# A change to a kernel

A Trainium2 kernel in Tile for eight cores. Each change is traced through the code before it is run; then its result is given, and at the end why.

## The inputs

From the reference program:

~~~python
D_MODEL = 1024
BATCH = 1
SEQ = 2048
DEPTH = 1
D_MIX = D_MODEL
D_LRU = D_MIX // 2
LRU_HEADS = 8
LRU_HEAD_DIM = D_LRU // LRU_HEADS
LRU_CONV = 4
LRU_C = 8.0
D_POOL = D_MIX - D_LRU
POOL_WINDOWS = (2, 4, 8, 16)
POOL_GROUPS = len(POOL_WINDOWS)
POOL_GROUP_DIM = D_POOL // POOL_GROUPS
D_IN = 2 * D_LRU + D_POOL
D_FF = 3 * D_MODEL
FFN_CONV = 3
D_PLE = 256
EPS = 1e-6
kernel_name = 'hybrid_rglru_pool_block'
_drawn_inputs = setup_float32
def setup_float32(seed: int = 0) -> dict:
    key = jax.random.key(0)
    ks = jax.random.split(key, 26)
    f32 = jnp.float32
    def nrm(k, shape, fan_in):
        return jax.random.normal(k, shape, f32) * (fan_in ** -0.5)
    def gain(k, shape):
        return 1.0 + 0.05 * jax.random.normal(k, shape, f32)
    def small(k, shape):
        return 0.02 * jax.random.normal(k, shape, f32)
    a_target = jax.random.uniform(ks[9], (DEPTH, D_LRU), f32, 0.9, 0.999)
    base = a_target ** (1.0 / LRU_C)
    lam = jnp.log(base) - jnp.log1p(-base)
    return {
        'x': jax.random.normal(ks[0], (BATCH, SEQ, D_MODEL), f32),
        'p': jax.random.normal(ks[1], (DEPTH, BATCH, SEQ, D_PLE), f32),
        'g_mix': gain(ks[2], (DEPTH, D_MODEL)),
        'w_in': nrm(ks[3], (DEPTH, D_MODEL, D_IN), D_MODEL),
        'w_conv_lru': nrm(ks[4], (DEPTH, LRU_CONV, D_LRU), LRU_CONV),
        'b_conv_lru': small(ks[5], (DEPTH, D_LRU)),
        'w_a': nrm(ks[6], (DEPTH, LRU_HEADS, LRU_HEAD_DIM, LRU_HEAD_DIM), LRU_HEAD_DIM),
        'b_a': small(ks[7], (DEPTH, D_LRU)),
        'w_x': nrm(ks[8], (DEPTH, LRU_HEADS, LRU_HEAD_DIM, LRU_HEAD_DIM), LRU_HEAD_DIM),
        'b_x': small(ks[10], (DEPTH, D_LRU)),
        'lam': lam,
        'w_pool': nrm(ks[11], (DEPTH, POOL_GROUPS, POOL_GROUP_DIM, POOL_GROUP_DIM), POOL_GROUP_DIM),
        'b_pool': small(ks[12], (DEPTH, D_POOL)),
        'pool_scale': gain(ks[13], (DEPTH, D_POOL)),
        'w_out': nrm(ks[14], (DEPTH, D_MIX, D_MODEL), D_MIX),
        'g_ffn': gain(ks[15], (DEPTH, D_MODEL)),
        'w_up': nrm(ks[16], (DEPTH, D_MODEL, 2 * D_FF), D_MODEL),
        'w_conv_ffn': nrm(ks[17], (DEPTH, FFN_CONV, 2 * D_FF), FFN_CONV),
        'b_conv_ffn': small(ks[18], (DEPTH, 2 * D_FF)),
        'w_down': nrm(ks[19], (DEPTH, D_FF, D_MODEL), D_FF),
        'g_ple': gain(ks[20], (DEPTH, D_MODEL)),
        'w_ple_gate': nrm(ks[21], (DEPTH, D_MODEL, D_MODEL), D_MODEL),
        'b_ple_gate': small(ks[22], (DEPTH, D_MODEL)),
        'w_ple_proj': nrm(ks[23], (DEPTH, D_PLE, D_MODEL), D_PLE),
        'g_final': gain(ks[24], (D_MODEL,)),
    }
def setup_float32(seed=0):
    import zlib
    import numpy as np
    out = dict(_drawn_inputs(seed))
    spreads = {}
    factors = {'b_a': 36.713,
     'b_x': 28.019,
     'b_pool': 4.837,
     'b_conv_ffn': 4.577,
     'g_ple': 8.0,
     'b_ple_gate': 47.963}
    for name, (base, spread) in spreads.items():
        noise = np.random.default_rng([zlib.crc32(name.encode()), seed]).standard_normal(out[name].shape)
        drawn = base * np.exp(spread * noise) if base else spread * noise
        out[name] = __import__('jax').numpy.asarray(drawn.astype(out[name].dtype))
    for name, factor in factors.items():
        out[name] = (out[name] * factor).astype(out[name].dtype)
    return out
def setup_inputs():
    return {k: jnp.asarray(v).astype(jnp.bfloat16) for k, v in setup_float32(0).items()}
~~~

## The kernel

This version passes the check below.

~~~python
from contextlib import ExitStack
import numpy as np
from concourse import bass, mybir
from concourse.libnrt import (PhysicalAddress, get_dma_mask_from_physical,
                              logical_to_physical_core_id)
from concourse.masks import make_identity
AF = mybir.ActivationFunctionType
ALU = mybir.AluOpType
F32 = mybir.dt.float32
BF16 = mybir.dt.bfloat16
ET = mybir.EngineType
ALL = ("core_a", "core_b", "hbm")
P = 128
D = 1024
T = 256
HF = 2
J = T + HF
HX = 18
NX = T + HX
W = 512
KD = D // P
FF = 3072
NP = FF // P
EPS = 1e-6
GROUPS = [list(range(8))]
WINDOWS = (2, 4, 8, 16)
def input_shard_spec():
    return {"p": (None, None, ALL, None)}
def _core_tables():
    t = np.zeros((8, 64 + 64 + 80), np.float32)
    for c in range(8):
        t[c, 0] = 1.0 if c > 0 else 0.0
        m = np.array([1.0 if r < c else 0.0 for r in range(8)], np.float32)
        t[c, 8:40] = np.tile(m, 4)
        t[c, 40:72] = np.tile(1.0 - m, 4)
        for g, w in enumerate(WINDOWS):
            for j in range(HX):
                tok = c * T - HF + j
                t[c, 80 + g * HX + j] = w / min(max(tok, 0) + 1, w)
    return t
def kernel(tc, ins, outs):
    nc = tc.nc
    out = outs[0]
    x = ins["x"]
    act = nc.scalar.activation
    dve = nc.vector
    pool = nc.gpsimd
    mm = nc.tensor.matmul
    pid = nc.sync.partition_id()
    tab_np = _core_tables()
    NT = tab_np.shape[1]
    tab_d = nc.inline_tensor(tab_np, name="core_tab")
    with ExitStack() as es:
        cst = es.enter_context(tc.sbuf_pool(name="cst", bufs=1))
        wp = es.enter_context(tc.sbuf_pool(name="wp", bufs=7))
        wd = es.enter_context(tc.sbuf_pool(name="wd", bufs=6))
        es.enter_context(tc.manual_schedule(engines={ET.PE, ET.SP}))
        ps = es.enter_context(tc.psum_pool(name="ps", bufs=8))
        front = ExitStack()
        front.enter_context(tc.manual_schedule(engines={ET.Activation, ET.DVE, ET.Pool}))
        def bank(name, dt=F32):
            return ps.tile([P, W if dt == F32 else 2 * W], dt, name=name, tag="bk")
        def wchunk(src2d, c, name, parts=1):
            t = wp.tile([P, KD, W], BF16, name=name, tag="w")
            n = W // parts
            for h in range(parts):
                nc.sync.dma_start(
                    out=t[:, :, h * n:(h + 1) * n],
                    in_=src2d[:, c * W + h * n:c * W + (h + 1) * n].rearrange("(k p) f -> p k f", p=P))
            return t
        xo = cst.tile([P, 2, D], BF16, name="xo")
        xh = cst.tile([P, D], BF16, name="xh")
        tab = cst.tile([P, NT], F32, name="tab")
        wab = cst.tile([P, 2, 4, P], BF16, name="wab")
        stA = cst.tile([P, P], BF16, name="stA")
        stB = cst.tile([P, P], BF16, name="stB")
        warm = cst.tile([P, W], BF16, name="warm")
        eps = cst.tile([P, 1], F32, name="eps")
        dve.memset(eps[:], EPS)
        dum = cst.tile([P, 1], F32, name="dum")
        act(dum[:], eps[:], AF.Exp)
        dve.memset(warm[:], 0.0)
        dve.memset(stA[:], 0.0)
        dve.memset(xh[:], 0.0)
        dve.memset(wab[:], 0.0)
        ident = cst.tile([P, P], BF16, name="ident")
        make_identity(nc, ident[:])
        every = cst.tile([P, 8, 8], F32, name="every")
        exch = ExitStack()
        xcc = exch.enter_context(tc.collective(replica_groups=GROUPS, shared_outs=[every[:]], sems=1))
        for a in range(2):
            nc.sync.dma_start(out=xo[:, a, :], in_=x[0, bass.ds(pid * T + a * P, P), :])
        hoff = (pid + 7) % 8 * T + (T - HX)
        nc.sync.dma_start(out=xh[:HX], in_=x[0, bass.ds(hoff, HX), :])
        w_in = ins["w_in"][0]
        nc.sync.dma_start(
            out=tab[:], in_=tab_d[bass.ds(pid, 1), :].partition_broadcast(P))
        w_lru = wchunk(w_in, 0, "w_lru", 2)
        def rows_of(names, t):
            r, at = 0, {}
            for k, eng in names:
                ap = ins[k][0]
                ap = ap.rearrange("k c -> (k c)") if len(ap.shape) == 2 else ap
                m = ap.shape[0] // P
                eng.dma_start(out=t[r:r + m, :], in_=ap.rearrange("(r c) -> r c", c=P))
                at[k] = r
                r += m
            return at, r
        stL = cst.tile([4, P], BF16, name="stL")
        nc.scalar.dma_start(out=stL[:], in_=ins["lam"][0].rearrange("(r c) -> r c", c=P))
        atA, nA = rows_of((("g_mix", nc.scalar), ("w_conv_lru", nc.scalar), ("b_conv_lru", pool),
                           ("b_a", pool), ("b_x", pool)), stA)
        for q, nm in enumerate(("w_a", "w_x")):
            wv = ins[nm][0].rearrange("(c two) i j -> two i c j", two=2)
            for h in range(2):
                pool.dma_start(out=wab[h * 64:(h + 1) * 64, q, :, h * 64:(h + 1) * 64], in_=wv[h])
        mhalf = cst.tile([P, 2], F32, name="mhalf")
        dve.memset(mhalf[:], -0.5)
        mean1 = cst.tile([P, P], BF16, name="mean1")
        dve.memset(mean1[:], 1.0 / D)
        wps = bank("wps")
        for i in range(8):
            mm(wps[:], warm[:, :P], warm[:], start=True, stop=True)
        w_pl = wchunk(w_in, 2, "w_pl")
        atB, nB = rows_of([(k, nc.sync) for k in ("b_pool", "pool_scale", "g_ffn", "g_ple")], stB)
        wpool = cst.tile([P, 4, P], BF16, name="wpool")
        nc.sync.dma_start(out=wpool[:], in_=ins["w_pool"][0].rearrange("g c d -> c g d"))
        w_gt = wchunk(w_in, 1, "w_gt")
        w_out = [wchunk(ins["w_out"][0], c, f"w_out{c}") for c in (0, 1)]
        stf = cst.tile([96, 2, P], BF16, name="stf")
        wcf = ins["w_conv_ffn"][0].rearrange("k (r c) -> (k r) c", c=P)
        nc.sync.dma_start(out=stf[0:96, 0, :], in_=wcf[0:96])
        nc.sync.dma_start(out=stf[0:48, 1, :], in_=wcf[96:144])
        nc.sync.dma_start(out=stf[48:96, 1, :], in_=ins["b_conv_ffn"][0].rearrange("(r c) -> r c", c=P))
        ptok = cst.tile([P, 2, 256], BF16, name="ptok")
        wproj = cst.tile([P, 2, D], BF16, name="wproj")
        def transpose_cols(src, n, name):
            pst = bank("pst", BF16)
            nc.tensor.transpose(pst[:, :n], src, ident[:n, :n])
            t = cst.tile([P, n], F32, name=name)
            dve.tensor_copy(t[:], pst[:, :n])
            return t
        mxs = ExitStack()
        mx = mxs.enter_context(tc.sbuf_pool(name="mx", bufs=1))
        stat = cst.tile([P, 8], F32, name="stat")
        lamT = transpose_cols(stL[:], 4, "lamT")
        for i in range(9):
            mm(wps[:], warm[:, :P], warm[:], start=True, stop=True)
        sm = cst.tile([P, 24, 4], F32, name="sm")
        lam = lamT[:]
        ab, e, d2, s, s2, q, sp, s4 = (sm[:, i, :] for i in range(8))
        dve.tensor_scalar(sp, lam, -1.0, 0.0, ALU.mult, ALU.max)
        act(ab, lam, AF.Abs)
        act(e, ab, AF.Exp, scale=-1.0)
        soft = [lambda: dve.tensor_scalar(d2, e, 2.0, None, ALU.add),
                lambda: dve.reciprocal(d2, d2),
                lambda: dve.tensor_tensor(s, e, d2, ALU.mult),
                lambda: dve.tensor_tensor(s2, s, s, ALU.mult),
                lambda: dve.tensor_scalar(q, s2, 1.0 / 13, None, ALU.mult)]
        for c_ in (11, 9, 7, 5, 3):
            soft.append(lambda c_=c_: dve.scalar_tensor_tensor(q, q, 1.0 / c_, s2, ALU.add, ALU.mult))
        soft += [lambda: dve.scalar_tensor_tensor(q, q, 1.0, s, ALU.add, ALU.mult),
                 lambda: dve.scalar_tensor_tensor(sp, q, 2.0, sp, ALU.mult, ALU.add),
                 lambda: dve.tensor_scalar(s4, sp, 4.0, None, ALU.mult)]
        junk = mx.tile([P, D], BF16, name="junk")
        junk2 = mx.tile([P, D], BF16, name="junk2", tag="j2")
        act(junk[:], xo[:, 0, :], AF.Square, scale=1.0 / 32, accum_out=stat[:, 0:1])
        dve.scalar_tensor_tensor(junk2[:], xo[:, 1, :], 1.0 / D, xo[:, 1, :], ALU.mult, ALU.mult,
                                 accum_out=stat[:, 1:2])
        act(junk[:, :W], xh[:, :W], AF.Square, scale=1.0 / 32, accum_out=stat[:, 2:3])
        dve.scalar_tensor_tensor(junk2[:, W:], xh[:, W:], 1.0 / D, xh[:, W:], ALU.mult, ALU.mult,
                                 accum_out=stat[:, 3:4])
        for f in soft[:5]:
            f()
        dgr = mx.tile([P, 3, P], BF16, name="dgr")
        pool.tensor_scalar(stat[:, 4:6], stat[:, 0:2], EPS, 1.0, ALU.add, ALU.mult)
        pool.tensor_tensor(stat[:, 4:6], stat[:, 4:6], mhalf[:], ALU.pow)
        pool.tensor_scalar(stat[:, 6:7], stat[:, 2:3], stat[:, 3:4], EPS, ALU.add, ALU.add)
        pool.tensor_tensor(stat[:, 6:7], stat[:, 6:7], mhalf[:, 0:1], ALU.pow)
        colA = transpose_cols(stA[:], P, "colA")
        def ca_(nm, i=0, n=1):
            return colA[:, atA[nm] + i:atA[nm] + i + n]
        for a in range(2):
            dve.tensor_scalar(dgr[:, a, :], ident[:], stat[:, 4 + a:5 + a], None, ALU.mult)
        dve.tensor_scalar(dgr[:, 2, :HX], ident[:, :HX], stat[:, 6:7], tab[:, 0:1], ALU.mult, ALU.mult)
        for f in soft[5:]:
            f()
        uT = mx.tile([P, KD, NX], BF16, name="uT", tag="uT")
        for k in range(KD):
            pt_ = bank("ptr")
            sl = slice(k * P, (k + 1) * P)
            mm(pt_[:, HX:HX + P], xo[:, 0, sl], dgr[:, 0, :], start=True, stop=True, skip_group_check=True)
            mm(pt_[:, HX + P:NX], xo[:, 1, sl], dgr[:, 1, :], start=False, stop=True, skip_group_check=True)
            mm(pt_[:, 0:HX], xh[:, sl], dgr[:, 2, :HX], start=False, stop=True, skip_group_check=True)
            if k % 2:
                dve.tensor_scalar(uT[:, k, :], pt_[:, :NX], ca_("g_mix", k), None, ALU.mult)
            else:
                act(uT[:, k, :], pt_[:, :NX], AF.Identity, scale=ca_("g_mix", k))
        half = cst.tile([P, 28], F32, name="half")
        pool.tensor_scalar(half[:], colA[:, atA["w_conv_lru"]:atA["w_conv_lru"] + 28], 0.5, 1.0, ALU.mult, ALU.mult)
        def hc(nm, i):
            o = atA[nm] - atA["w_conv_lru"] + i
            return half[:, o:o + 1]
        def inproj(w, c, lo, name):
            z = bank(name)
            for k in range(KD):
                mm(z[:, :NX - lo], w[:, k, c * P:(c + 1) * P], uT[:, k, lo:],
                   start=(k == 0), stop=(k == KD - 1))
            return z
        LZ = HX - HF - 3
        NL = NX - LZ
        NZ = NX - 1
        xc = mx.tile([P, 4, J], F32, name="xc")
        xcb = mx.tile([P, 4, J], BF16, name="xcb")
        tg = mx.tile([P, 4, 2, J], F32, name="tg")
        vv = mx.tile([P, 4, J], F32, name="vv")
        vs = mx.tile([P, 4], F32, name="vs")
        av = mx.tile([P, 4, J], F32, name="av")
        a2 = mx.tile([P, 4, J], F32, name="a2")
        tt = mx.tile([P, 4, J], F32, name="tt", tag="tt")
        hh = mx.tile([P, 4, J], F32, name="hh")
        pp = mx.tile([P, 4, J], F32, name="pp")
        zp = mx.tile([P, 4, NZ], BF16, name="zp")
        yT = mx.tile([P, KD, J], BF16, name="yT")
        mine = mx.tile([P, 4, 2], F32, name="mine")
        zero = mx.tile([P, J], F32, name="zero")
        wpa = cst.tile([P, 3, 4, P], BF16, name="wpa")
        pool.memset(zero[:], 0.0)
        def conv_act(c, z):
            act(xc[:, c, :], z[:, 3:3 + J], AF.Identity, scale=hc("w_conv_lru", 12 + c),
                bias=hc("b_conv_lru", c))
        def conv(*steps):
            for c, k in steps:
                dve.scalar_tensor_tensor(xcb[:, c, :] if k == 2 else xc[:, c, :], zs[c][:, k:k + J],
                                         hc("w_conv_lru", 4 * k + c), xc[:, c, :], ALU.mult, ALU.add)
        def mask_xc(pr):
            m = pr_(xcb, pr)[:, :, 0:HF]
            dve.tensor_scalar(m, m, tab[:, 0:1], None, ALU.mult)
        def gate(c):
            for q_, nm in enumerate(("b_a", "b_x")):
                g = bank("g")
                mm(g[:, :J], wab[:, q_, c, :], xcb[:, c, :], start=True, stop=True)
                act(tg[:, c, q_, :], g[:, :J], AF.Tanh, bias=hc(nm, c))
        def vcol(c):
            dve.scalar_tensor_tensor(vv[:, c, :], tg[:, c, 0, :], 1.0, s4[:, c:c + 1].to_broadcast([P, J]),
                                     ALU.add, ALU.mult, accum_out=vs[:, c:c + 1])
        def pr_(t, pr):
            return t[:, 2 * pr:2 * pr + 2, :]
        def gx(pr):
            return tg[:, 2 * pr:2 * pr + 2, 1, :]
        def pool_in(g):
            z = inproj(w_pl, g, 1, "zp")
            if g == 3:
                return z
            act(zp[:, g, :], z[:, :NZ], AF.Identity)
        l1 = mx.tile([P, 4, NZ], BF16, name="l1", tag="l1")
        l2 = mx.tile([P, 3, NZ], BF16, name="l2", tag="l2")
        def pool_sums(pr):
            sl = slice(2 * pr, 2 * pr + 2)
            pool.tensor_tensor(l1[:, sl, 1:], zp[:, sl, 1:], zp[:, sl, :NZ - 1], ALU.add)
            lo = max(2 * pr, 1)
            pool.tensor_tensor(l2[:, lo - 1:2 * pr + 1, 3:], l1[:, lo:2 * pr + 2, 3:],
                               l1[:, lo:2 * pr + 2, 1:NZ - 2], ALU.add)
        zs = [inproj(w_lru, c, LZ, "zl") for c in range(4)]
        for g, w in enumerate(WINDOWS):
            pool.tensor_scalar(wpa[:, 0, g, :], wpool[:, g, :], 1.0 / w, 1.0, ALU.mult, ALU.mult)
            pool.tensor_scalar(wpa[:, 1, g, :], wpool[:, g, :], -1.0, 1.0, ALU.mult, ALU.mult)
        for c in range(3):
            conv_act(c, zs[c])
        conv((0, 0), (0, 1), (1, 0), (0, 2), (1, 1))
        gate(0)
        conv((2, 0), (1, 2), (2, 1))
        conv_act(3, zs[3])
        pool_in(0)
        vcol(0)
        gate(1)
        conv((3, 0), (2, 2), (3, 1))
        vcol(1)
        conv((3, 2),)
        mask_xc(0)
        pool_in(1)
        pool_sums(0)
        gate(2)
        act(pr_(tt, 0), pr_(vv, 0), AF.Tanh)
        act(pr_(a2, 0), pr_(vv, 0), AF.Exp, scale=-2.0)
        dve.scalar_tensor_tensor(gx(0), gx(0), 1.0, pr_(xcb, 0), ALU.add, ALU.mult)
        gate(3)
        vcol(2)
        vcol(3)
        pool_in(2)
        zp3 = pool_in(3)
        act(pr_(tt, 1), pr_(vv, 1), AF.Tanh)
        act(pr_(a2, 1), pr_(vv, 1), AF.Exp, scale=-2.0)
        dve.scalar_tensor_tensor(pr_(tt, 0), pr_(a2, 0), 1.0, pr_(tt, 0), ALU.add, ALU.mult)
        mask_xc(1)
        dve.tensor_tensor(vs[:], vs[:], vv[:, :, T], ALU.subtract)
        dve.scalar_tensor_tensor(gx(1), gx(1), 1.0, pr_(xcb, 1), ALU.add, ALU.mult)
        dve.tensor_tensor(vs[:], vs[:], vv[:, :, T + 1], ALU.subtract)
        dve.scalar_tensor_tensor(pr_(tt, 1), pr_(a2, 1), 1.0, pr_(tt, 1), ALU.add, ALU.mult)
        dve.tensor_copy(zp[:, 3, :], zp3[:, :NZ])
        act(mine[:, :, 0], vs[:], AF.Exp, scale=-1.0)
        act(pr_(tt, 0), pr_(tt, 0), AF.Sqrt)
        act(pr_(av, 0), pr_(a2, 0), AF.Sqrt)
        act(pr_(tt, 1), pr_(tt, 1), AF.Sqrt)
        act(pr_(av, 1), pr_(a2, 1), AF.Sqrt)
        pool_sums(1)
        NS = NZ - J + HX
        o = NZ - J
        l3 = mx.tile([P, 2, NS], F32, name="l3")
        l4 = mx.tile([P, NS], F32, name="l4")
        sbc = mx.tile([P, 4, HX], BF16, name="sbc")
        pool.tensor_tensor(l3[:, :, 7:], l2[:, 1:3, 7:NS], l2[:, 1:3, 3:NS - 4], ALU.add)
        pool.tensor_tensor(l4[:, 15:], l3[:, 1, 15:], l3[:, 1, 7:NS - 8], ALU.add)
        for g, src in enumerate((l1[:, 0], l2[:, 0], l3[:, 0], l4)):
            pool.tensor_tensor(sbc[:, g, :], src[:, o:NS], tab[:, 80 + g * HX:80 + (g + 1) * HX], ALU.mult)
        def p_scan(c):
            dve.tensor_tensor_scan(pp[:, c, :], av[:, c, :], zero[:], 1.0, ALU.mult, ALU.add)
        for pr in range(2):
            dve.tensor_tensor(gx(pr), pr_(tt, pr), gx(pr), ALU.mult)
            for c in (2 * pr, 2 * pr + 1):
                dve.tensor_tensor_scan(hh[:, c, :], av[:, c, :], tg[:, c, 1, :], 0.0, ALU.mult, ALU.add)
        dve.tensor_copy(mine[:, :, 1], hh[:, :, T - 1])
        (recv,) = xcc.sems
        xcc.remote_dma_broadcast_einops(
            every[:], mine[:].rearrange("p a b -> p (a b)"), remote_sem=recv,
            repeat="R p f -> S p R f")
        xcc.wait_inc(recv, 16, acquire=[every[:]])
        exch.close()
        zg = [inproj(w_gt, c, HX - HF, "zg") for c in range(4)]
        colB = transpose_cols(stB[:nB], nB, "colB")
        cf0 = transpose_cols(stf[:, 0, :], 96, "cf0")
        cf1 = transpose_cols(stf[:, 1, :], 96, "cf1")
        def cb_(nm, i=0, n=1):
            return colB[:, atB[nm] + i:atB[nm] + i + n]
        bps = sm[:, 12, :]
        dve.tensor_tensor(bps, cb_("b_pool", 0, 4), cb_("pool_scale", 0, 4), ALU.mult)
        p_scan(0)
        p_scan(1)
        gg = mx.tile([P, 4, J], F32, name="gg", tag="tt")
        for c in range(4):
            act(gg[:, c, :], zg[c][:, :J], AF.Gelu_apprx_tanh)
        for g in range(4):
            yp = bank("yp")
            src = l1[:, 0] if g == 0 else l2[:, g - 1]
            mm(yp[:, :J], wpa[:, 1, g, :], zp[:, g, o:], start=True, stop=False, skip_group_check=True)
            for sft in range(0, WINDOWS[g], 4):
                mm(yp[:, HX:J], wpa[:, 0, g, :], src[:, o + HX - sft:NZ - sft], start=False,
                   stop=False, skip_group_check=True)
            mm(yp[:, 0:HX], wpa[:, 0, g, :], sbc[:, g, :], start=False, stop=True, skip_group_check=True)
            act(yT[:, 4 + g, :], yp[:, :J], AF.Identity, scale=cb_("pool_scale", g), bias=bps[:, g:g + 1])
        nc.scalar.preload_act_table_set("natural_log_exp_and_others")
        for c in range(4):
            if c > 1:
                p_scan(c)
            dve.tensor_tensor(pp[:, c, :], pp[:, c, :], gg[:, c, :], ALU.mult)
            pool.tensor_tensor(hh[:, c, :], hh[:, c, :], gg[:, c, :], ALU.mult)
        ca = mx.tile([P, 4, 8], F32, name="ca")
        ch = mx.tile([P, 4, 8], F32, name="ch")
        co = mx.tile([P, 4, 8], F32, name="co")
        ev = every[:].rearrange("p r (c t) -> p t c r", t=2)
        flat = lambda t: t.rearrange("p c r -> p (c r)")
        mk = tab[:, 8:40].rearrange("p (c r) -> p c r", r=8)
        dve.tensor_tensor(ca[:], ev[:, 0], mk, ALU.mult)
        dve.tensor_tensor(ch[:], ev[:, 1], mk, ALU.mult)
        dve.tensor_tensor(flat(ca[:]), flat(ca[:]), tab[:, 40:72], ALU.add)
        dve.memset(ca[:, :, 0:1], 0.0)
        dve.tensor_tensor_scan(flat(co[:]), flat(ca[:]), flat(ch[:]), 0.0, ALU.mult, ALU.add)
        for c in range(4):
            dve.scalar_tensor_tensor(yT[:, c, :], pp[:, c, :], co[:, c, 7:8], hh[:, c, :],
                                     ALU.mult, ALU.add)
        hT = cst.tile([P, KD, J], BF16, name="hT")
        vT = cst.tile([P, KD, J], BF16, name="vT")
        hg = mx.tile([P, KD, J], BF16, name="hg", tag="uT")
        sq = mx.tile([P, KD, J], BF16, name="sq", tag="dgc")
        hps = []
        def wo(d, k):
            return w_out[d // 4][:, k, (d % 4) * P:(d % 4 + 1) * P]
        for d in range(KD):
            hp = bank("hp")
            hps.append(hp)
            sl = slice(d * P, (d + 1) * P)
            for k in range(4):
                mm(hp[:, :J], wo(d, 4 + k), yT[:, 4 + k, :], start=(k == 0), stop=False,
                   skip_group_check=True)
            mm(hp[:, 0:HF], xh[:, sl], ident[:, HX - HF:HX], start=False, stop=False,
               skip_group_check=True)
            for a in range(2):
                mm(hp[:, HF + a * P:HF + (a + 1) * P], xo[:, a, sl], ident[:], start=False, stop=False,
                   skip_group_check=True)
        for d in range(KD):
            hp = hps[d]
            for k in range(4):
                mm(hp[:, :J], wo(d, k), yT[:, k, :], start=False, stop=(k == 3), skip_group_check=True)
            act(sq[:, d, :], hp[:, :J], AF.Square)
            if d % 2:
                act(hT[:, d, :], hp[:, :J], AF.Identity)
            else:
                dve.tensor_copy(hT[:, d, :], hp[:, :J])
            if d >= 1:
                e_ = pool if d - 1 in (0, 2, 4) else dve
                e_.tensor_scalar(hg[:, d - 1, :], hT[:, d - 1, :], cb_("g_ffn", d - 1), 1.0, ALU.mult, ALU.mult)
        dve.tensor_scalar(hg[:, 7, :], hT[:, 7, :], cb_("g_ffn", 7), 1.0, ALU.mult, ALU.mult)
        dve.tensor_scalar(hg[:, :, 0:HF], hg[:, :, 0:HF], tab[:, 0:1], None, ALU.mult)
        ss = bank("ss")
        for d in range(KD):
            mm(ss[:, :J], mean1[:], sq[:, d, :], start=(d == 0), stop=(d == KD - 1))
        rf = mx.tile([P, J], F32, name="rf")
        rs = mx.tile([P, J], BF16, name="rs")
        act(rf[:], ss[:, :J], AF.Ln, bias=eps[:])
        act(rs[:], rf[:], AF.Exp, scale=-0.5)
        nc.scalar.preload_act_table(AF.Gelu_apprx_tanh)
        for d in range(KD):
            dve.tensor_tensor(vT[:, d, :], hg[:, d, :], rs[:], ALU.mult)
        front.close()
        def tap(k, i):
            r = k * 48 + i
            return (cf0 if r < 96 else cf1)[:, r % 96:r % 96 + 1]
        def fbias(i):
            return cf1[:, 48 + i:49 + i]
        mxs.close()
        fp = es.enter_context(tc.sbuf_pool(name="fp", bufs=1, reuse_waits="tile"))
        hF = fp.tile([P, NP, T], BF16, name="hF")
        w_up, w_down = ins["w_up"][0], ins["w_down"][0]
        bg_bc = cst.tile([P, D], BF16, name="bg_bc")
        gf_bc = cst.tile([P, D], BF16, name="gf_bc")
        acc = {}
        for a in range(2):
            acc[a] = [bank("acc"), bank("acc")]
            for d in range(KD):
                mm(acc[a][d // 4][:, (d % 4) * P:(d % 4 + 1) * P],
                   hT[:, d, HF + a * P:HF + (a + 1) * P], ident[:],
                   start=(d % 4 == 0), stop=False, skip_group_check=True)
        def gate_loads(t):
            dve.tensor_copy(t[:, 0, 0:8], every[:, 0, :])
        def down(a, i, lo, n):
            mm(acc[a][lo // W][:, lo % W:lo % W + n], hF[:, i, a * P:(a + 1) * P],
               wdn[i // 4][:, i % 4, lo:lo + n], start=False, stop=(i == NP - 1), skip_group_check=True)
        wdn, wple, og = [], [], []
        pT = fp.tile([P, 2, T], BF16, name="pT")
        proj = cst.tile([P, 2, D], BF16, name="proj")
        def proj_part(j):
            if j == 0:
                ptb = bank("ptb", BF16)
                for k in range(2):
                    for a in range(2):
                        nc.tensor.transpose(ptb[:, k * T + a * P:k * T + (a + 1) * P],
                                            ptok[:, a, k * P:(k + 1) * P], ident[:])
                dve.tensor_copy(pT[:].rearrange("p k t -> p (k t)"), ptb[:, :2 * T])
                return
            a, n = (j - 1) // 2, (j - 1) % 2
            pj = bank("pj")
            for k in range(2):
                mm(pj[:], pT[:, k, a * P:(a + 1) * P], wproj[:, k, n * W:(n + 1) * W],
                   start=(k == 0), stop=(k == 1))
            act(proj[:, a, n * W:(n + 1) * W], pj[:], AF.Identity, scale=0.5)
        LAG = 2
        for i in range(NP):
            if i % 4 == 0:
                wg = wchunk(w_up, i // 4, "wg")
                wv_ = wchunk(w_up, 6 + i // 4, "wv")
                t = wd.tile([P, 4, D], BF16, name="wdn", tag="wdn")
                if i == 0:
                    gate_loads(t)
                nc.sync.dma_start(out=t[:], in_=w_down[i * P:(i + 4) * P, :].rearrange(
                    "(k p) f -> p k f", p=P))
                wdn.append(t)
                if i == 0:
                    nc.sync.dma_start(out=ptok[:], in_=ins["p"][0, 0].rearrange("(a q) c -> q a c", q=P))
                    nc.sync.dma_start(out=wproj[:], in_=ins["w_ple_proj"][0].rearrange("(k q) f -> q k f", q=P))
            cs = slice((i % 4) * P, (i % 4 + 1) * P)
            tl = []
            for half, w in enumerate((wg, wv_)):
                u = bank("u")
                for k in range(KD):
                    mm(u[:, :J], w[:, k, cs], vT[:, k, :], start=(k == 0), stop=(k == KD - 1))
                ti = half * NP + i
                t = fp.tile([P, T], F32, name="t", tag=f"t{half}", bufs=3)
                act(t[:], u[:, 2:2 + T], AF.Identity, scale=tap(2, ti), bias=fbias(ti))
                for k in (1, 0):
                    dve.scalar_tensor_tensor(t[:], u[:, k:k + T], tap(k, ti), t[:], ALU.mult, ALU.add)
                tl.append(t)
            act(tl[0][:], tl[0][:], AF.Gelu_apprx_tanh)
            dve.tensor_tensor(hF[:, i, :], tl[0][:], tl[1][:], ALU.mult)
            if i >= LAG:
                for n in range(2):
                    down(0, i - LAG, n * W, W)
            if i >= 8 and i % 3 == 2 and (i - 8) // 3 < 5:
                proj_part((i - 8) // 3)
        for c in range(2):
            wple.append(wchunk(ins["w_ple_gate"][0], c, f"wple{c}"))
        nc.sync.dma_start(out=bg_bc[:], in_=ins["b_ple_gate"][0:1, :].partition_broadcast(P))
        nc.sync.dma_start(out=gf_bc[:], in_=ins["g_final"][None, :].partition_broadcast(P))
        for k in range(KD):
            for c in range(2):
                pool.tensor_scalar(wple[c][:, k, :], wple[c][:, k, :], cb_("g_ple", k), 1.0, ALU.mult, ALU.mult)
        for s_ in range(4):
            og.append(wp.tile([P, KD, W], BF16, name=f"og{s_}", tag="w"))
        st2 = fp.tile([P, 2, 16], F32, name="st2")
        ple = {}
        def norm_col(a, src, dst):
            lo, n = src
            t = st2[:, a, 14:15]
            dve.tensor_scalar(t, st2[:, a, lo:lo + 1], st2[:, a, lo + 1:lo + 2], EPS, ALU.add, ALU.add)
            for j in range(2, n):
                dve.tensor_tensor(t, t, st2[:, a, lo + j:lo + j + 1], ALU.add)
            pool.tensor_tensor(st2[:, a, dst:dst + 1], t, mhalf[:, 0:1], ALU.pow)
        def ple_part(a, j, lo, n):
            if a not in ple:
                hb = fp.tile([P, D], BF16, name="hb", tag="hb", bufs=2)
                jk = fp.tile([P, W], BF16, name="jk", tag="jk", bufs=2)
                qT = fp.tile([P, D], BF16, name="qT", tag="qT", bufs=2)
                ple[a] = hb, jk, qT, bank("qps", BF16)
            hb, jk, qT, qps = ple[a]
            src = acc[a][lo // W][:, lo % W:lo % W + n]
            dve.tensor_copy(hb[:, lo:lo + n], src)
            act(jk[:, :n], src, AF.Square, scale=1.0 / 32, accum_out=st2[:, a, j:j + 1])
        def ple_tr(a, lo, n):
            hb, jk, qT, qps = ple[a]
            for k in range(lo // P, (lo + n) // P):
                nc.tensor.transpose(qps[:, k * P:(k + 1) * P], hb[:, k * P:(k + 1) * P], ident[:])
            dve.tensor_copy(qT[:, lo:lo + n], qps[:, lo:lo + n])
        def ple_mm(a, ks):
            hb, jk, qT, qps = ple[a]
            if 0 in ks:
                ple[a, "gp"] = [bank("gp"), bank("gp")]
            gp = ple[a, "gp"]
            for n in range(2):
                for k in ks:
                    mm(gp[n][:], qT[:, k * P:(k + 1) * P], wple[n][:, k, :],
                       start=(k == 0), stop=(k == KD - 1))
        def ple_out(a, width, cc):
            hb, jk, qT, qps = ple[a]
            gp = ple[a, "gp"]
            nsub = D // width
            for j in range(nsub):
                lo = j * width
                ns = slice(lo, lo + width)
                lg = fp.tile([P, W], F32, name="lg", tag="lg", bufs=2)
                lt = fp.tile([P, W], BF16, name="lt", tag="lt", bufs=2)
                h2 = acc[a][lo // W][:, lo % W:lo % W + width]
                dve.scalar_tensor_tensor(lg[:, :width], gp[lo // W][:, lo % W:lo % W + width],
                                         st2[:, a, 4:5], bg_bc[:, ns], ALU.mult, ALU.add)
                act(lt[:, :width], lg[:, :width], AF.Tanh, scale=0.5)
                dve.scalar_tensor_tensor(lt[:, :width], lt[:, :width], 1.0, proj[:, a, ns], ALU.add, ALU.mult)
                mm(h2, ident[:], lt[:, :width], start=False, stop=True, skip_group_check=True)
                act(jk[:, :width], h2, AF.Square, scale=1.0 / 32, accum_out=st2[:, a, 5 + j:6 + j])
            norm_col(a, (5, nsub), 10)
            r = st2[:, a, 10:11]
            fo = [fp.tile([P, W], BF16, name="fo", tag="fo", bufs=4) for _ in range(2)]
            dve.scalar_tensor_tensor(fo[0][:], acc[a][0][:], r, gf_bc[:, :W], ALU.mult, ALU.mult)
            gather(a, 0, fo[0], cc)
            fs = fp.tile([P, W], BF16, name="fs", tag="fs", bufs=1)
            act(fs[:], acc[a][1][:], AF.Identity, scale=r)
            dve.tensor_tensor(fo[1][:], fs[:], gf_bc[:, W:], ALU.mult)
            gather(a, 1, fo[1], cc)
        def gather(a, n, fo, cc):
            s_ = 2 * a + n
            dst = og[s_]
            for arm in tc.SwitchCoreId([ET.Pool], n=128):
                r = arm.logical % 8
                phys = [logical_to_physical_core_id(arm.logical - r + q_, arm.node_id_4, trn_type="TRN2")
                        for q_ in range(8)]
                pa = PhysicalAddress.from_phys(phys[0], node_id=arm.node_id_4)
                cc.remote_dma(dst[:, r, :], fo[:], remote_sem=cc.sems[s_],
                              dma_engine_mask=get_dma_mask_from_physical(phys[r], phys[0]),
                              pid=pa.pnc, routing_id=pa.rid)
                if r == 0:
                    total = sum(get_dma_mask_from_physical(f, phys[0]).bit_count() for f in phys)
                    cc.wait_inc(cc.sems[s_], total, acquire=[dst[:]])
            view = out[0].rearrange("(r a p) f -> a p r f", r=8, a=2)[a][:, :, n * W:(n + 1) * W]
            with tc.If(pid == 0):
                nc.sync.dma_start(out=view, in_=dst[:])
        with tc.collective(replica_groups=GROUPS, shared_outs=[t[:] for t in og], sems=4) as cc:
            for i in range(NP - LAG, NP):
                for n in range(2):
                    down(0, i, n * W, W)
            for n in range(2):
                ple_part(0, n, n * W, W)
            norm_col(0, (0, 2), 4)
            for i in range(8):
                down(1, i, 0, W)
            ple_tr(0, 0, D)
            for i in range(8, NP):
                down(1, i, 0, W)
            ple_part(1, 0, 0, W)
            ple_mm(0, range(KD))
            for i in range(8):
                down(1, i, W, 384)
            ple_tr(1, 0, W)
            for i in range(8, NP):
                down(1, i, W, 384)
            ple_part(1, 1, W, 384)
            ple_out(0, W, cc)
            ple_mm(1, range(4))
            ple_tr(1, W, 384)
            for i in range(NP):
                down(1, i, W + 384, P)
            ple_part(1, 2, W + 384, P)
            ple_mm(1, range(4, 7))
            ple_tr(1, W + 384, P)
            ple_mm(1, range(7, KD))
            norm_col(1, (0, 3), 4)
            ple_out(1, 256, cc)
~~~

## The check

Each version is built for the chip and then run in the instruction-level simulator with its race detector on. The run must end, and the outputs must be finite and agree with the reference within bounds. A version can fail by a data race, a semaphore race, a deadlock, NaN or inf, wrong values, a read of memory that it has not written, or a refusal by the build. The simulator fills memory that was never written with NaN and refuses most reads of bytes that still belong to an earlier tile. Tile gives a tile its slot at its first write; tiles of one tag take their slots in the order in which the code first writes them, while other ready work may be reordered; a deadlock over slots is found when the kernel is built.

## Change 1, to the kernel above

~~~diff
--- before.py
+++ after.py
@@ -32,7 +32,11 @@
         t[c, 0] = 1.0 if c > 0 else 0.0
         m = np.array([1.0 if r < c else 0.0 for r in range(8)], np.float32)
         t[c, 8:40] = np.tile(m, 4)
-        t[c, 40:72] = np.tile(1.0 - m, 4)
+        later = 1.0 - m
+        later[0] = 0.0
+        t[c, 40:72] = np.tile(later, 4)
+        m[0] = 0.0
+        t[c, 152:184] = np.tile(m, 4)
         for g, w in enumerate(WINDOWS):
             for j in range(HX):
                 tok = c * T - HF + j
@@ -125,13 +129,13 @@
         atB, nB = rows_of([(k, nc.sync) for k in ("b_pool", "pool_scale", "g_ffn", "g_ple")], stB)
         wpool = cst.tile([P, 4, P], BF16, name="wpool")
         nc.sync.dma_start(out=wpool[:], in_=ins["w_pool"][0].rearrange("g c d -> c g d"))
-        w_gt = wchunk(w_in, 1, "w_gt")
-        w_out = [wchunk(ins["w_out"][0], c, f"w_out{c}") for c in (0, 1)]
         stf = cst.tile([96, 2, P], BF16, name="stf")
         wcf = ins["w_conv_ffn"][0].rearrange("k (r c) -> (k r) c", c=P)
         nc.sync.dma_start(out=stf[0:96, 0, :], in_=wcf[0:96])
         nc.sync.dma_start(out=stf[0:48, 1, :], in_=wcf[96:144])
         nc.sync.dma_start(out=stf[48:96, 1, :], in_=ins["b_conv_ffn"][0].rearrange("(r c) -> r c", c=P))
+        w_gt = wchunk(w_in, 1, "w_gt")
+        w_out = [wchunk(ins["w_out"][0], c, f"w_out{c}") for c in (0, 1)]
         ptok = cst.tile([P, 2, 256], BF16, name="ptok")
         wproj = cst.tile([P, 2, D], BF16, name="wproj")
         def transpose_cols(src, n, name):
@@ -183,8 +187,7 @@
         for a in range(2):
             dve.tensor_scalar(dgr[:, a, :], ident[:], stat[:, 4 + a:5 + a], None, ALU.mult)
         dve.tensor_scalar(dgr[:, 2, :HX], ident[:, :HX], stat[:, 6:7], tab[:, 0:1], ALU.mult, ALU.mult)
-        for f in soft[5:]:
-            f()
+        soft = iter(soft[5:])
         uT = mx.tile([P, KD, NX], BF16, name="uT", tag="uT")
         for k in range(KD):
             pt_ = bank("ptr")
@@ -233,6 +236,9 @@
             for c, k in steps:
                 dve.scalar_tensor_tensor(xcb[:, c, :] if k == 2 else xc[:, c, :], zs[c][:, k:k + J],
                                          hc("w_conv_lru", 4 * k + c), xc[:, c, :], ALU.mult, ALU.add)
+                f = next(soft, None)
+                if f:
+                    f()
         def mask_xc(pr):
             m = pr_(xcb, pr)[:, :, 0:HF]
             dve.tensor_scalar(m, m, tab[:, 0:1], None, ALU.mult)
@@ -255,12 +261,12 @@
             act(zp[:, g, :], z[:, :NZ], AF.Identity)
         l1 = mx.tile([P, 4, NZ], BF16, name="l1", tag="l1")
         l2 = mx.tile([P, 3, NZ], BF16, name="l2", tag="l2")
-        def pool_sums(pr):
-            sl = slice(2 * pr, 2 * pr + 2)
-            pool.tensor_tensor(l1[:, sl, 1:], zp[:, sl, 1:], zp[:, sl, :NZ - 1], ALU.add)
-            lo = max(2 * pr, 1)
-            pool.tensor_tensor(l2[:, lo - 1:2 * pr + 1, 3:], l1[:, lo:2 * pr + 2, 3:],
-                               l1[:, lo:2 * pr + 2, 1:NZ - 2], ALU.add)
+        def pool_sums(g):
+            pool.tensor_tensor(l1[:, g, 1:], zp[:, g, 1:], zp[:, g, :NZ - 1], ALU.add)
+            if g:
+                pool.tensor_tensor(l2[:, g - 1, 3:], l1[:, g, 3:], l1[:, g, 1:NZ - 2], ALU.add)
+        def p_scan(c):
+            dve.tensor_tensor_scan(pp[:, c, :], av[:, c, :], zero[:], 1.0, ALU.mult, ALU.add)
         zs = [inproj(w_lru, c, LZ, "zl") for c in range(4)]
         for g, w in enumerate(WINDOWS):
             pool.tensor_scalar(wpa[:, 0, g, :], wpool[:, g, :], 1.0 / w, 1.0, ALU.mult, ALU.mult)
@@ -280,6 +286,7 @@
         mask_xc(0)
         pool_in(1)
         pool_sums(0)
+        pool_sums(1)
         gate(2)
         act(pr_(tt, 0), pr_(vv, 0), AF.Tanh)
         act(pr_(a2, 0), pr_(vv, 0), AF.Exp, scale=-2.0)
@@ -298,12 +305,18 @@
         dve.tensor_tensor(vs[:], vs[:], vv[:, :, T + 1], ALU.subtract)
         dve.scalar_tensor_tensor(pr_(tt, 1), pr_(a2, 1), 1.0, pr_(tt, 1), ALU.add, ALU.mult)
         dve.tensor_copy(zp[:, 3, :], zp3[:, :NZ])
+        colB = transpose_cols(stB[:nB], nB, "colB")
+        cf0 = transpose_cols(stf[:, 0, :], 96, "cf0")
+        cf1 = transpose_cols(stf[:, 1, :], 96, "cf1")
+        act(pr_(av, 0), pr_(vv, 0), AF.Exp, scale=-1.0)
+        p_scan(0)
+        p_scan(1)
         act(mine[:, :, 0], vs[:], AF.Exp, scale=-1.0)
         act(pr_(tt, 0), pr_(tt, 0), AF.Sqrt)
-        act(pr_(av, 0), pr_(a2, 0), AF.Sqrt)
         act(pr_(tt, 1), pr_(tt, 1), AF.Sqrt)
         act(pr_(av, 1), pr_(a2, 1), AF.Sqrt)
-        pool_sums(1)
+        pool_sums(2)
+        pool_sums(3)
         NS = NZ - J + HX
         o = NZ - J
         l3 = mx.tile([P, 2, NS], F32, name="l3")
@@ -313,8 +326,6 @@
         pool.tensor_tensor(l4[:, 15:], l3[:, 1, 15:], l3[:, 1, 7:NS - 8], ALU.add)
         for g, src in enumerate((l1[:, 0], l2[:, 0], l3[:, 0], l4)):
             pool.tensor_tensor(sbc[:, g, :], src[:, o:NS], tab[:, 80 + g * HX:80 + (g + 1) * HX], ALU.mult)
-        def p_scan(c):
-            dve.tensor_tensor_scan(pp[:, c, :], av[:, c, :], zero[:], 1.0, ALU.mult, ALU.add)
         for pr in range(2):
             dve.tensor_tensor(gx(pr), pr_(tt, pr), gx(pr), ALU.mult)
             for c in (2 * pr, 2 * pr + 1):
@@ -327,15 +338,10 @@
         xcc.wait_inc(recv, 16, acquire=[every[:]])
         exch.close()
         zg = [inproj(w_gt, c, HX - HF, "zg") for c in range(4)]
-        colB = transpose_cols(stB[:nB], nB, "colB")
-        cf0 = transpose_cols(stf[:, 0, :], 96, "cf0")
-        cf1 = transpose_cols(stf[:, 1, :], 96, "cf1")
         def cb_(nm, i=0, n=1):
             return colB[:, atB[nm] + i:atB[nm] + i + n]
         bps = sm[:, 12, :]
         dve.tensor_tensor(bps, cb_("b_pool", 0, 4), cb_("pool_scale", 0, 4), ALU.mult)
-        p_scan(0)
-        p_scan(1)
         gg = mx.tile([P, 4, J], F32, name="gg", tag="tt")
         for c in range(4):
             act(gg[:, c, :], zg[c][:, :J], AF.Gelu_apprx_tanh)
@@ -360,10 +366,10 @@
         ev = every[:].rearrange("p r (c t) -> p t c r", t=2)
         flat = lambda t: t.rearrange("p c r -> p (c r)")
         mk = tab[:, 8:40].rearrange("p (c r) -> p c r", r=8)
-        dve.tensor_tensor(ca[:], ev[:, 0], mk, ALU.mult)
+        mka = tab[:, 152:184].rearrange("p (c r) -> p c r", r=8)
+        dve.tensor_tensor(ca[:], ev[:, 0], mka, ALU.mult)
         dve.tensor_tensor(ch[:], ev[:, 1], mk, ALU.mult)
         dve.tensor_tensor(flat(ca[:]), flat(ca[:]), tab[:, 40:72], ALU.add)
-        dve.memset(ca[:, :, 0:1], 0.0)
         dve.tensor_tensor_scan(flat(co[:]), flat(ca[:]), flat(ch[:]), 0.0, ALU.mult, ALU.add)
         for c in range(4):
             dve.scalar_tensor_tensor(yT[:, c, :], pp[:, c, :], co[:, c, 7:8], hh[:, c, :],
@@ -387,10 +393,16 @@
             for a in range(2):
                 mm(hp[:, HF + a * P:HF + (a + 1) * P], xo[:, a, sl], ident[:], start=False, stop=False,
                    skip_group_check=True)
+        def sumsq(d):
+            mm(ss[:, :J], mean1[:], sq[:, d, :], start=(d == 0), stop=(d == KD - 1))
         for d in range(KD):
             hp = hps[d]
             for k in range(4):
                 mm(hp[:, :J], wo(d, k), yT[:, k, :], start=False, stop=(k == 3), skip_group_check=True)
+            if d == 2:
+                ss = bank("ss")
+            if d >= 2:
+                sumsq(d - 2)
             act(sq[:, d, :], hp[:, :J], AF.Square)
             if d % 2:
                 act(hT[:, d, :], hp[:, :J], AF.Identity)
@@ -401,9 +413,8 @@
                 e_.tensor_scalar(hg[:, d - 1, :], hT[:, d - 1, :], cb_("g_ffn", d - 1), 1.0, ALU.mult, ALU.mult)
         dve.tensor_scalar(hg[:, 7, :], hT[:, 7, :], cb_("g_ffn", 7), 1.0, ALU.mult, ALU.mult)
         dve.tensor_scalar(hg[:, :, 0:HF], hg[:, :, 0:HF], tab[:, 0:1], None, ALU.mult)
-        ss = bank("ss")
-        for d in range(KD):
-            mm(ss[:, :J], mean1[:], sq[:, d, :], start=(d == 0), stop=(d == KD - 1))
+        sumsq(KD - 2)
+        sumsq(KD - 1)
         rf = mx.tile([P, J], F32, name="rf")
         rs = mx.tile([P, J], BF16, name="rs")
         act(rf[:], ss[:, :J], AF.Ln, bias=eps[:])
~~~

### Trace

1. The hunks in order.
 - `_core_tables`: columns 40:72 take `later` with entry 0 zeroed; new columns 152:184 hold `m` with entry 0 zeroed.
 - The `w_gt` and `w_out` chunk loads move behind the three `stf` DMAs (tag `w`, 7 slots; SP queue).
 - `soft[5:]` becomes an iterator, and `conv` draws one item after each step (DVE, tile `sm`).
 - `pool_sums` goes from pairs to single groups (Pool; `zp`, `l1`, `l2`); `p_scan` is defined earlier.
 - `colB`, `cf0`, `cf1` transposes and `p_scan(0)`, `p_scan(1)` move ahead of the square roots (PE, DVE; tag `bk`, 8 banks).
 - `av` for pair 0 becomes `Exp` of `vv` with scale -1.
 - The carry uses `mka` and loses a memset.
 - The sum of squares enters the `hp` loop through `sumsq` (bank `ss`).

2. Table. The row has 64 + 64 + 80 = 208 columns. The pool corrections end at 80 + 4·18 = 152, so 152:184 is free and in range. Does `m[0] = 0.0` reach back into 8:40? `np.tile` had already copied, and `later = 1.0 - m` is a new array made before the change. For core 0, `m` is all 0, so `later` is 0,1,...,1. For core 3, `m` is 1,1,1,0,0,0,0,0, `later` is 0,0,0,1,1,1,1,1, and the new mask is 0,1,1,0,0,0,0,0.
 At rank 0, `ca` = ev·0 + 0 = 0, the value the memset gave; at other ranks it is ev·m + (1 - m) as before. `ch` still uses the old `mk`, so rank 0's end state enters.
 Could ev·0 be NaN? `every` holds exp(-vs) and finite states from all eight cores, acquired by `xcc.wait_inc(recv, 16, acquire=[every[:]])`. The product is 0. The scan over the flattened 32 elements restarts at each c. The DMA fills all NT columns of `tab`, so 152:184 is written. `mka` is [P, 4, 8], matching `ca`.

3. Load order. Tag `w` receives w_lru, w_pl, w_gt, w_out0, w_out1: five of seven slots, in the same order. `stf` is a `cst` tile outside that rotation. Nothing waits for a release here.

4. Deferred softplus. Length: 5 + 5 + 3 = 13, so eight remain. The first `conv` has five steps: (0,0),(0,1),(1,0),(0,2),(1,1); it emits the terms 11, 9, 7, 5, 3. The second has three: (2,0),(1,2),(2,1); it emits the `q` close, `sp`, then `s4`. Later calls get None from `next(soft, None)`.
 The first reader of `s4` is `vcol(0)`, which comes after the second `conv` and `pool_in(0)`. It is DVE behind DVE in the written order, and Tile tracks the dependency. The Trainium skill warns that a DVE read after write without a semaphore can be stale, but here Tile generates the waits.
 Do the lambdas pick up rebound names? They look up `q`, `s`, `s2`, `sp`, `s4` when run. Between the list and the second `conv`, the kernel scope assigns `a`, `soft`, `k`, `pt_`, `sl`, `half`, `LZ`, `NL`, `NZ`, `zs`, `g`, `w`, `f`, `c`, the helper functions and the tile names; `gate` uses a local `q_`; `c_` is a default argument. The `for q, nm` loop runs before `sm` is split. None of the five is rebound. The `f` inside `conv` is local, and `soft` is the iterator by the time `conv` is called.

5. Pool sums. Old pair 0: l1 groups 0,1 and l2[0:1] from l1 group 1. New: g=0 writes l1[0]; g=1 writes l1[1] and l2[0]. Old pair 1: l1[2:4], l2[1:3]. New g=2 gives l2[1], and g=3 gives l2[2]. Shapes are [P, NZ-1] and [P, NZ-3] on both sides. Calls 0 and 1 follow `pool_in(1)`; calls 2 and 3 follow `dve.tensor_copy(zp[:, 3, :], zp3[:, :NZ])`. All operands are in SBUF, so Pool may use them. The later reads of `l2[:, 1:3, 7:NS]` follow all four calls.

6. `av` for pair 0. Before: sqrt(exp(-2v)); now exp(-v), the same number. `vv` groups 0 and 1 are whole after `vcol(0)` and `vcol(1)`. `a2` pair 0 is still written and still read by the `tt` product. Nothing changes `vv` in place; `vs` subtracts columns T and T+1 from its own tile. The `Exp` error the Trainium skill gives, 165 ULP, is tiny against bf16 outputs. Pair 1 keeps Sqrt, and its `p_scan(2)`, `p_scan(3)` still come later.
 `p_scan(0)` reads `av[:, 0, :]` and `zero`, which Pool memset before the convs. The write of `av` is emitted just before it. `pp` has no earlier user.

7. Does moving the transposes make a cycle among banks or engines? The bank order near them is g1a, g1b, zp1, g2a, g2b, g3a, g3b, zp2, zp3, colB, cf0, cf1. Eight back from colB is g1b, from cf0 zp1, from cf1 g2a. Their readers are activations emitted earlier (`gate(1)`, `pool_in(1)`, `gate(2)`), none of which needs a later DVE instruction.
 The transposes also need `stB` and `stf`, whose SP loads have no wait on compute. DVE's copies wait on PE, whose earlier work has been supplied. ACT's `Exp` for `av` needs only `vv`. No edge goes back.
 Next: zg0..3 take g2b, g3a, g3b, zp2; yp0..3 take zp3, colB, cf0, cf1, each with readers already emitted. Then hp0..7 take the zg and yp banks, released by the Gelu and the `yT` activations. The first `cb_` call comes after `colB`. The `cst` tile set is unchanged, so space is unchanged.

8. `ss` inside the loop. All eight banks hold hp0..7 when the second loop starts. At d=2 PE runs hp[2]'s four matmuls, then `sumsq(0)` writes `ss` for the first time and must wait for a bank. hp[0]'s last uses are the d=0 Square on ACT and the `tensor_copy` on DVE. Both are emitted in trip 0 and wait on PE's trip 0, not on `ss`, so hp[0] frees. Had the first write stood at d=0 ahead of its readers, there would be a cycle; here there is none.
 Data: d=2 reads sq[0], d=4 reads sq[2], d=7 reads sq[5]; the tail does sq[6] and sq[7]. Each was written in an earlier trip. `start` falls at d=0 and `stop` at d=7, once each. `ss` is bound at d==2 before the first call.

9. Can the open `ss` group disturb the hp groups? By the Trainium skill, `first_mm` clears bits over the one 2 KiB bank it writes, on the quadrants covered. `ss` sits in the freed bank, and hp[3..7] are in others. Later hp matmuls in d=3..7 keep their set bits from the first loop. ACT reading hp[d] while PE writes `ss` is in another bank. `acc` takes its banks after hp1 to hp4 have been read in the loop.

10. Weighing. The riskiest new access is the first write of `ss` with eight hp banks live. It closes on trip 0's `act(sq[:, d, :], hp[:, :J], AF.Square)` and `dve.tensor_copy(hT[:, d, :], hp[:, :J])`, which precede it and free hp[0]. Next is the late binding of the softplus lambdas, closed by no rebinding and by `s4` coming on the eighth conv step before `vcol(0)`. No fault remains, so the forecast is a pass.

Verdict before the run: it passes the check (chance of passing: 92 in 100).

### Result

The version passed the check.

## Why change 1 passed

A near version read memory that it had not written, or went out of bounds:

~~~text
concourse.bass_interp.WorkerFailure: Worker process crashed during simulation: 1 (exit code 1), 2 (exit code 1), 3 (exit code 1), 4 (exit code 1), 5 (exit code 1), 6 (exit code 1), 7 (exit code 1), 8 (exit code 1)
Worker 1 raised RuntimeError: Attempt to read data for sbuf tensor av_279 (id: 43) accessed memory that's uninitialized
(The other workers' errors are in this exception's `raised`, and on stderr.)
~~~

From that version to this one:

~~~diff
--- before.py
+++ after.py
@@ -309,7 +309,7 @@
         cf0 = transpose_cols(stf[:, 0, :], 96, "cf0")
         cf1 = transpose_cols(stf[:, 1, :], 96, "cf1")
+        act(pr_(av, 0), pr_(vv, 0), AF.Exp, scale=-1.0)
         p_scan(0)
         p_scan(1)
-        act(pr_(av, 0), pr_(vv, 0), AF.Exp, scale=-1.0)
         act(mine[:, :, 0], vs[:], AF.Exp, scale=-1.0)
         act(pr_(tt, 0), pr_(tt, 0), AF.Sqrt)
~~~

The most fragile place is the moved pair `p_scan(0)`, `p_scan(1)`. Each scan reads `av[:, c, :]`, and after the change the only writer of groups 0 and 1 is `act(pr_(av, 0), pr_(vv, 0), AF.Exp, scale=-1.0)`; the old `act(pr_(av, 0), pr_(a2, 0), AF.Sqrt)` is gone. Tile derives a read-after-write wait from the order in which the code writes the accesses. With the `Exp` line in front of the scans, DVE waits for ScalarE.

The near version differs only in that the `Exp` line stood after both scans. No write of `av` preceded the reads, so there was nothing to wait for, and the run stopped with "sbuf tensor av_279" and "accessed memory that's uninitialized". The message names the tensor but not the instruction; `p_scan(0)` is the likely reader, being first in the code. The deciding rule comes from the code's order and the message.

The operands are ready too: `vcol(0)` and `vcol(1)` write `vv` for groups 0 and 1, and `pool.memset(zero[:], 0.0)` stands earlier. The kernel before the change was safe because its scans came after all the square roots. The other risk, `ss` with eight `hp` banks live, closes because the readers of `hps[0]` are emitted in trip 0, before `ss = bank("ss")` at `d == 2`.

On a chip. No chip run of this version is shown, and a pass in the simulator leaves that open.

The trace in hindsight. The forecast was right. Step 6 decided it: "The write of `av` is emitted just before it." That is exactly the line order in which the near version differs.

Step 9 is right in "`acc` takes its banks after hp1 to hp4 have been read in the loop". `ss` has the bank of `hps[0]`, the first `acc` pair takes the banks of `hps[1]` and `hps[2]`, and the second pair those of `hps[3]` and `hps[4]`.

Recounted: 13 softplus items with 8 deferred, 208 columns with 152:184 free, banks eight back from `colB`, `cf0` and `cf1`. The pass settles the doubt on the late-bound lambdas, in the simulator only, and the doubt on the bank for `ss`, which was settled when the kernel was built.

To carry over. When a change moves a reader earlier and also replaces the producer of its operand, check that the new producing line stands before the reader in the code, since Tile orders a read only after writes already emitted.
